# A change to a kernel

A Trainium2 kernel in raw Bass. Each change is traced through the code before it is run; then its result is given, and at the end why.

## The inputs

From the reference program:

~~~python
D_MODEL = 1024
BATCH = 1
SEQ = 512
DEPTH = 2
N_MIXERS = 2
N_MLA = (DEPTH + 1) // 2
N_HGRN = DEPTH // 2
MLA_HEADS = 8
MLA_Q_LORA = 512
MLA_KV_LORA = 256
MLA_NOPE = 128
MLA_ROPE = 64
MLA_V = 128
ROPE_BASE = 10000.0
ATTN_BLOCK = 128
HGRN_HEADS = 8
HGRN_DK = D_MODEL // HGRN_HEADS
HGRN_DV = D_MODEL // HGRN_HEADS
HGRN_CHUNK = 32
D_FF = 4 * D_MODEL
EPS = 1e-6
CHUNK = 64
Q_BLOCK = 128
A_HEADS = 8
A_LAT = 128
IDX_HEADS = 8
IDX_DIM = 64
TOPK_MAX = 256
A_Q_COLS = A_HEADS * A_LAT
A_IN_COLS = A_Q_COLS + A_LAT + IDX_HEADS * IDX_DIM + IDX_DIM + IDX_HEADS
B_HEADS = D_MODEL // 256
B_DK = D_MODEL // B_HEADS
B_DV = 2 * B_DK
B_IN_COLS = 2 * D_MODEL + 2 * (B_HEADS * B_DV)
D_FF_2 = 2816
CONV_W = 3
N_A = (DEPTH + N_MIXERS - 1) // N_MIXERS
N_B = DEPTH // N_MIXERS
_drawn_inputs = setup_inputs
def setup_inputs(seed=0):
    out = dict(first_inputs(seed))
    for name, value in second_inputs(seed + 1).items():
        if name != "x":
            out[name + "_2"] = value
    return out
def setup_inputs(seed=0):
    import zlib
    import numpy as np
    out = dict(_drawn_inputs(seed))
    spreads = {}
    factors = {'hgrn_lb_logits': 7.977,
     'norm_mix_g_2': 3.666,
     'norm_ffn_g_2': 5.184,
     'a_q_g_2': 8.0,
     'a_k_g_2': 8.0,
     'a_iq_g_2': 8.0,
     'a_ik_g_2': 8.0,
     'b_out_g_2': 8.0,
     'f_conv_b_2': 8.0}
    for name, (base, spread) in spreads.items():
        noise = np.random.default_rng([zlib.crc32(name.encode()), seed]).standard_normal(out[name].shape)
        drawn = base * np.exp(spread * noise) if base else spread * noise
        out[name] = __import__('jax').numpy.asarray(drawn.astype(out[name].dtype))
    for name, factor in factors.items():
        out[name] = (out[name] * factor).astype(out[name].dtype)
    return out
~~~

## The kernel

This version passes the check below. Parts that the changes do not touch are left out, as marked.

~~~python
from contextlib import ExitStack
import numpy as np
import concourse.bass as bass
from concourse import mybir
F32 = mybir.dt.float32
F32R = mybir.dt.float32r
I32 = mybir.dt.int32
ALU = mybir.AluOpType
ACT = mybir.ActivationFunctionType
P = 128
T = 512
TB = T // P
D = 1024
DC = D // P
RING = 4
# ... lines 16 to 19 left out
MLA_HEADS, MLA_Q, MLA_KV, MLA_NOPE, MLA_ROPE, MLA_V = 8, 512, 256, 128, 64, 128
# ... lines 21 to 68 left out
    def __init__(self, sem, per=1, credit=0):
        self.sem, self.per, self.credit = sem, per, credit
    def at(self, j, i=0):
        return self.sem, i * self.per + (j + 1 + self.credit)
class Slab:
    def __init__(self, kc, units, parts, across=False):
        self.kc, self.units, self.parts, self.across = kc, units, parts, across
        self.loads = len(parts(0))
class Stage:
    def __init__(self, before, turns, slabs):
        self.turns, self.slabs = turns, slabs
# ... lines 80 to 87 left out
        self.first, at = [], 0
# ... lines 89 to 98 left out
    def bank(self, j):
        return (self.base + j) % RING
    def done(self, j, i=0):
        return i * self.per + (self.base + j + 1)
# ... lines 103 to 112 left out
        last = min(self.before_last, self.slabs[-1].units) if self.turns > 1 else self.before_last
        return i * self.per + self.base - last
def turns(eng, n, body):
# ... lines 116 to 127 left out
def program(nc, x, positions, norm_gains, mla_w_in, mla_q_norm, mla_kv_norm, mla_w_uq, mla_w_ukv, mla_w_o, hgrn_w_in,
# ... lines 129 to 131 left out
    with ExitStack() as ctx:
        def sb(name, width, dt=F32, parts=P):
            return ctx.enter_context(nc.sbuf_tensor(name, [parts, width], dt))
        def sem(name):
            return ctx.enter_context(nc.semaphore(name))
        def signal(name, per=1, credit=0):
            return Signal(sem(name), per, credit)
# ... lines 139 to 141 left out
        def shared(name, per=1, turns=1):
            s, used = shared_sems.get(name) or (sem(name), 0)
            shared_sems[name] = s, used + per * turns
            return Signal(s, per, used)
        def tile(t, c, width=T):
            return t[:, bass.ds(c * width, width)]
        raw = [sb(f"raw{r}", SLAB) for r in range(2)]
        w_hi = [sb(f"w_hi{r}", DC * P, F32R) for r in range(RING)]
        w_lo = [sb(f"w_lo{r}", DC * P, F32R) for r in range(RING)]
        hT = sb("hT", DC * T)
        a_hi, a_lo = sb("a_hi", DC * T, F32R), sb("a_lo", DC * T, F32R)
        g_hi, g_lo = sb("g_hi", DC * T, F32R), sb("g_lo", DC * T, F32R)
        acc = sb("acc", DC * T)
# ... lines 155 to 159 left out
        ident, ones, ones_half = tab["ident"], tab["ones"], tab["ones_half"]
# ... lines 161 to 178 left out
        psum = [ctx.enter_context(nc.psum_tensor(f"proj{b}", [P, T], F32)) for b in range(RING)]
        aux = [ctx.enter_context(nc.psum_tensor(f"aux{b}", [P, T], F32)) for b in range(4)]
# ... lines 181 to 184 left out
        at = 0
# ... lines 186 to 224 left out
        def kpn(w):
            return w.rearrange("(k p) n -> p k n", p=P)
# ... lines 227 to 231 left out
        def stage(n, slabs):
            s = Stage(stages[-1] if stages else None, n, slabs)
            stages.append(s)
            return s
        w_in = kpn(mla_w_in[0])
        kr0 = MLA_Q + MLA_KV
        st_mla_in = stage(1, [plain(mla_w_in[0], width=P, col=lambda i, c=c: c * P) for c in range(2)] + [
            plain(mla_w_in[0], col=lambda i: 256),
            Slab(DC, 1, lambda i: [(64 * r, 64, w_in[:, :, kr0:kr0 + 64]) for r in range(2)]),
            plain(mla_w_in[0], col=lambda i: MLA_Q)])
        KR_UNIT, KV_UNIT = 4, 5
        uq = kpn(mla_w_uq[0])
# ... lines 244 to 251 left out
        ukv = kpn(mla_w_ukv[0])
# ... lines 253 to 256 left out
        def turn_slabs(t):
            q, k = ([Slab(kc, n, lambda i, a=a, parts=parts: parts(a)) for a in (t, t + 2)]
                    for kc, n, parts in ((MLA_Q // P, 3, uq_parts), (MLA_KV // P, 2, key_parts)))
            return [q[0], k[0], q[1], Slab(MLA_KV // P, 1, lambda i: value_parts(t), across=True), k[1]]
        st_mla = [stage(1, turn_slabs(t)) for t in range(0, MLA_HEADS, MLA_TURN)]
        PAIR, VALUES = 5, 8
        KEYS = (3, 4, 9, 10)
        def square_out(w):
            return stage(1, [plain(w, col=lambda i, c=c: c * 256) for c in range(4)])
        st_mla_o = square_out(mla_w_o[0])
        def mlp_stage(l):
            return stage(FF // D, [plain(mlp_w1[l], col=lambda i, c=c: i * D + c * 256) for c in range(4)]
                         + [plain(mlp_w2[l], k0=lambda i: i * DC, col=lambda i, c=c: c * 256) for c in range(4)])
        st_mlp = [mlp_stage(0)]
        hg_w = kpn(hgrn_w_in[0])
        st_hg = stage(HG_HEADS, [Slab(DC, 2, lambda i, a=a: [(128 * r, 128, hg_w[:, :, bass.ds(i * P + (a + r) * D, P)])
# ... lines 273 to 275 left out
        dsa_w = kpn(a_w_in_2[0])
# ... lines 277 to 280 left out
        st_dsa = stage(1, [
            plain(a_w_in_2[0], col=lambda i: o2),
            plain(a_w_in_2[0], width=P, col=lambda i: o2 + 2 * P),
            Slab(DC, 1, lambda i: [(0, IDX_KW, dsa_w[:, :, o3:o3 + IDX_KW]), (IDX_KW, P - IDX_KW, dsa_w[:, :, o3:o3 + P - IDX_KW])]),
            plain(a_w_in_2[0], width=P, col=lambda i: o2 + 3 * P),
            plain(a_w_in_2[0], width=P, col=lambda i: o1)]
            + [plain(a_w_in_2[0], col=lambda i, c=c: 256 * c) for c in range(4)])
        st_dsa_o = square_out(a_w_out_2[0])
        def ffn_stages(l):
            up = kpn(f_w_up_2[l])
            def blocks(n, first, size):
# ... lines 292 to 297 stand in the diff
            return [(blocks(full, 0, DC), 0, DC), (blocks(1, full * DC, FF2C - full * DC), full * DC, FF2C - full * DC)]
        st_ffn = [ffn_stages(0)]
        dq, dv = RET_HEADS * RET_DK, RET_HEADS * RET_DV
        def ret_slabs(part, h):
            w, v0 = b_w_in_2[0], 2 * dq
            if part == "qk":
                return [plain(w, col=lambda i, c=c: h(i) * RET_DK + c) for c in (0, dq)]
            if part == "out":
                return [plain(b_w_out_2[0], k0=lambda i: h(i) * (RET_DV // P), kc=RET_DV // P, width=512,
                              col=lambda i, c=c: 512 * c) for c in range(2)]
            if part == "v":
                return [Slab(DC // 2, 2, lambda i, k=k: [(0, RET_DV, kpn(w)[:, k:k + DC // 2, bass.ds(h(i) * RET_DV + v0, RET_DV)])],
                             across=True) for k in (0, DC // 2)]
            return [plain(w, col=lambda i, c=c: h(i) * RET_DV + v0 + dv + 256 * c) for c in range(2)]
        this, following, final = (lambda i: i), (lambda i: i + 1), (lambda i: RET_HEADS - 1)
        st_ret_qk = stage(1, ret_slabs("qk", this))
        st_ret = stage(RET_HEADS - 1, ret_slabs("v", this) + ret_slabs("g", this) + ret_slabs("qk", following)
                       + ret_slabs("out", this))
        st_ret_end = stage(1, ret_slabs("v", final) + ret_slabs("g", final) + ret_slabs("out", final))
        st_ffn.append(ffn_stages(1))
        loaded = [sem("loaded0"), sem("loaded1")]
        hi_split, lo_split = sem("hi_split"), sem("lo_split")
        unit_done = sem("unit_done")
        bank_free = [sem(f"bank_free{b}") for b in range(RING)]
        def raw_view(slot, s):
            if s.across:
                return raw[slot][:, 0:s.kc * T].rearrange("p (k n) -> p k n", k=s.kc)
            return raw[slot][:, 0:s.kc * s.units * P].rearrange("p (k n) -> p k n", k=s.kc)
        first_in, tables_in, rows_in, x_in = sem("first_in"), sem("tables_in"), sem("rows_in"), sem("x_in")
        norms_in, norms_turned, norms_ready = sem("norms_in"), sem("norms_turned"), sem("norms_ready")
        FIRST_TABLES = ("small", "ident", "ones")
        FIRST_IN, TABLES_IN = 16 * (1 + len(FIRST_TABLES)), 16 * (len(TABLE_WIDTH) - len(FIRST_TABLES) + 1)
        stored = sem("stored")
        turned = signal("turned")
        x_turned, h_ready = signal("x_turned"), signal("h_ready")
        sq_ready, sq_used = signal("sq_ready"), signal("sq_used")
        log_ready, rstd_ready = signal("log_ready"), signal("rstd_ready")
        setup = signal("setup")
        lb_exp = signal("lb_exp")
# ... lines 337 to 339 left out
        class Norm:
            squares = groups_done = 0
            def __init__(self, chunks, turns=1, groups=1, matrix=ones, size=None, bank=aux[0]):
                self.chunks, self.per, self.gper = chunks, chunks * groups, groups
                self.matrix, self.bank, self.size = matrix, bank, size or chunks * P
                self.base, self.gbase = Norm.squares, Norm.groups_done
                Norm.squares += turns * self.per
                Norm.groups_done += turns * groups
            def square(self, act, src, c, g=0, i=0):
                m, n = self.base + g * self.chunks + c, len(sq)
                before = m - n + 1 if c >= n else m - c
                if before > 0:
                    act.wait_ge(sq_used.sem, i * self.per + before)
# ... lines 353 to 369 left out
            def root(self, act, g=0, i=0, users=None, to=rstd):
# ... lines 371 to 374 left out
                act.activation(log_ms, self.bank[:], ACT.Ln, bias=eps, scale=1.0 / self.size).then_inc(log_ready.sem, 1)
# ... lines 376 to 444 left out
        class Split:
# ... lines 446 to 448 left out
            def free(self, dve, c, i=0):
                sem, value = self.low.at(c - 2 if c >= 2 else -1, i)
                if not isinstance(value, int) or value > 0:
                    dve.wait_ge(sem, value)
            def round(self, act, dst, c, i=0):
                act.wait_ge(*self.whole.at(c, i))
                act.copy(dst, self.tiles[c % 2]).then_inc(self.high.sem, 1)
            def rest(self, dve, dst, hi, c, i=0):
                dve.wait_ge(*self.high.at(c, i))
                dve.tensor_tensor(dst, self.tiles[c % 2], hi.bitcast(F32), ALU.subtract).then_inc(self.low.sem, 1)
        def open_unit(pe, st, j, i):
            pe.wait_ge(lo_split, st.done(j, i))
            if st.base + j >= RING:
                pe.wait_ge(bank_free[st.bank(j)], st.uses(j, i))
        def unit_chunk(pe, st, j, k, kc, hi, lo, k0=0, used=None):
            r = st.bank(j)
            w = slice(k * P, k * P + P)
            xh, xl = tile(hi, k0 + k), tile(lo, k0 + k)
# ... lines 467 to 469 left out
            if k == kc - 1:
                last.then_inc(unit_done, 1)
            elif used:
                last.then_inc(used.sem, 1)
        def unit(pe, st, j, kc, hi, lo, i=0, k0=0, ready=None):
# ... lines 475 to 479 left out
        def units_together(pe, st, js, pre, i):
            for j in js:
                open_unit(pe, st, j, i)
            for k in range(DC):
# ... lines 484 to 489 left out
                pe.wait_ge(*pre.low.at(k))
                for j in js:
                    r = st.bank(j)
                    last = pe.matmul(psum[r][:], w_hi[r][:, w], tile(a_lo, k), start=False, stop=k == DC - 1)
                    if k == DC - 1:
                        last.then_inc(unit_done, 1)
        def unit_pair(pe, st, j, kc, hi, lo, i, ready):
# ... lines 497 to 502 left out
            pe.wait_ge(*ready(kc - 1))
            for u in (j, j + 1):
                unit_chunk(pe, st, u, kc - 1, kc, hi, lo)
        def arrived(eng, st, j, i=0):
            eng.wait_ge(unit_done, st.done(j, i))
# ... lines 508 to 510 left out
        def emptied(eng, st, j, i=0):
            eng.wait_ge(bank_free[st.bank(j)], st.uses(j, i) + 1)
        class LateNorm:
# ... lines 514 to 519 left out
            def act(self, act, h_at, to=rstd):
                for c in range(DC):
                    act.wait_ge(*h_at(c))
# ... lines 523 to 530 left out
            def rest(self, dve, c, src=lambda c: tile(hT, c)):
                dve.wait_ge(*self.high.at(c))
                dve.scalar_tensor_tensor(tile(a_lo, c), src(c), self.column(c), tile(a_hi, c).bitcast(F32),
                                         ALU.mult, ALU.subtract).then_inc(self.low.sem, 1)
# ... lines 535 to 546 left out
        class PostNorm:
# ... lines 548 to 554 left out
            def dve(self, dve, then=None):
                dve.wait_ge(*self.norm.ready())
                for c in range(DC + 1):
                    if c < DC:
# ... lines 559 to 563 left out
                        dve.tensor_tensor(tile(hT, c), tile(hT, c), self.scaled_in, ALU.add).then_inc(self.added.sem, 1)
                    if c >= 1 and then:
                        then.rest(dve, c - 1)
        class Attention:
# ... lines 568 to 608 left out
            def dve(self, dve, i, bias, out_lo, out_hi):
                for s in range(self.n + 6):
                    if s < self.n:
                        w, r = self.keys(s), slice(s % RING, s % RING + 1)
                        dve.wait_ge(*self.scores.at(s, i))
                        plain_wait(dve, s % RING)
# ... lines 615 to 633 left out
            def act(self, act, i, out_hi):
                for s in range(self.n + 5):
                    t = s - 3
                    if 0 <= t < self.n:
                        w = self.keys(t)
                        act.wait_ge(*self.turned.at(t, i))
                        act.copy(self.pt[t % 2][:, 0:w], self.t_bank(t, i)[:, 0:w]).then_inc(self.turned_out.sem, 1)
# ... lines 641 to 648 left out
                    if s >= 5 and s - 5 == hh * TB + TB - 1:
                        act.wait_ge(*self.out.at(hh, i))
                        act.copy(out_hi(hh), self.o_bank(hh, i)[:]).then_inc(self.out_hi.sem, 1)
# ... lines 652 to 677 left out
        class Mlp:
# ... lines 679 to 701 left out
            def act(self, act, h_at):
                self.pre.act(act, h_at)
                act.activation(self.factor, log_ms, ACT.Exp, scale=-1.0).then_inc(self.factor_ready.sem, 1)
                def block(i):
                    for j in range(DC):
                        emptied(act, self.st, j, i)
                        self.split.free(act, j, i)
                        act.activation(self.square[j % 2], self.relu[j % 2],
                                       ACT.Square).then_inc(self.split.whole.sem, 1)
                        act.wait_ge(*self.split.whole.at(j, i))
                        act.copy(tile(g_hi, j), self.square[j % 2]).then_inc(self.split.high.sem, 1)
# ... lines 713 to 717 left out
            def dve(self, dve, then=None):
                self.pre.adds(dve)
                def block(i, first, last):
                    for j in range(DC + 1):
# ... lines 722 to 729 left out
                        if j >= 1:
                            dve.wait_ge(*self.split.high.at(j - 1, i))
                            dve.tensor_tensor(tile(g_lo, j - 1), self.square[(j - 1) % 2],
                                              tile(g_hi, j - 1).bitcast(F32), ALU.subtract).then_inc(self.split.low.sem, 1)
                    if first:
                        dve.wait_ge(*self.factor_ready.at(0))
                    for m in range(DC):
                        bank = arrived(dve, self.st, DC + m, i)
                        if first:
                            dve.tensor_tensor(tile(acc, m), bank[:], self.factor, ALU.mult).then_inc(*taken(self.st, DC + m))
                        else:
                            dve.tensor_tensor(tile(acc, m), bank[:], tile(acc, m), ALU.add).then_inc(*taken(self.st, DC + m))
# ... lines 742 to 748 left out
        class OutProj:
# ... lines 750 to 765 left out
            def act(self, act):
                for m in range(DC):
                    bank = arrived(act, self.st, m)
                    self.post.norm.square(act, bank[:], m)
                    act.copy(tile(acc, m), bank[:]).then_inc(*taken(self.st, m))
# ... lines 771 to 797 left out
        hg_o = signal("hg_o")
        hg_squares, hg_log, hg_rstd = r_square, r_log, r_col
        hg_ytok = tmp[1]
        hg_summed, hg_logged, hg_rooted, hg_scaled, hg_y_turned = (
            signal(f"hg_{n}") for n in ("summed", "logged", "rooted", "scaled", "y_turned"))
        first_halves, half_high = signal("first_halves"), signal("half_high")
        s_hg = Split(1, HG_HEADS)
        post_hg = PostNorm(40, tile(F, 7))
        out_hg = OutProj(st_hg_o, g_hi, g_lo, post_hg)
# ... lines 807 to 813 left out
        idx_rel = [tile(F, 18), tile(F, 19), tile(acc, 6), tile(acc, 7)]
# ... lines 815 to 817 left out
        n_iq = Norm(3, size=IDX_DIM, bank=aux[3])
        n_ik = Norm(1, matrix=ones_half, size=IDX_DIM)
        n_iq_last = Norm(1, size=IDX_DIM, bank=aux[3])
        n_key = Norm(1, bank=aux[2])
        idx_ready, key_gained, key_ready = signal("idx_ready", 2), signal("key_gained"), signal("key_ready")
        c_turned, c_ready = signal("c_turned"), signal("c_ready")
        wi_ready, wi_scaled = signal("wi_ready"), signal("wi_scaled")
        r_sums, r_ready, r_factors = (signal(n) for n in ("r_sums", "r_ready", "r_factors"))
        rel_ready, rel_taken, rel_scaled, rel_first, rel_added = (
            signal(n) for n in ("rel_ready", "rel_taken", "rel_scaled", "rel_first", "rel_added"))
        dsa_bias_ready = signal("dsa_bias_ready")
        DSA_TURN = 4
        DSA_COLS = DSA_TURN * TB
        n_dq = Norm(DSA_TURN, groups=DSA_HEADS // DSA_TURN, size=DSA_LAT, bank=aux[2])
        q_ln_ready, q_rough_ready = (signal(f"q_{n}_ready", DSA_HEADS // DSA_TURN) for n in ("ln", "rough"))
        q_step = signal("q_step", 5)
# ... lines 834 to 840 left out
        class Ffn:
            def __init__(self, l):
                self.l = l
                self.pre = LateNorm("ffn", DC * l, tile(F, 14), load=l == 1)
                self.u = [[tile(F, 6 + 2 * s + r) for r in range(2)] for s in range(2)]
                self.x = [[aux[2 * s + r][:] for r in range(2)] for s in range(2)]
                self.parts = []
                for k, (st, first, size) in enumerate(st_ffn[l]):
                    self.parts.append((st, first, size, Split(size, st.turns), shared("ffn_tap2", 2 * size, st.turns),
# ... lines 850 to 855 stand in the diff
            def pe(self, pe):
                for st, first, size, split, *_ in self.parts:
                    def block(i, start):
                        start = start and first == 0
                        if start:
                            unit(pe, st, 0, DC, a_hi, a_lo, i, ready=self.pre.low.at)
                            unit(pe, st, 1, DC, a_hi, a_lo, i)
# ... lines 863 to 868 stand in the diff
                    turns_from(pe, st.turns, block)
            def act(self, act, h_at):
                self.pre.act(act, h_at)
                l = self.l
                for st, first, size, split, tap2, tap1, tap0, silu in self.parts:
                    def block(i):
                        for j in range(size):
                            for s in range(2):
                                c = i * DC + first + j + s * FF2C
                                u = self.u[s][j % 2]
                                emptied(act, st, 2 * j + s, i)
                                act.activation(u, self.x[s][j % 2], ACT.Identity, bias=conv_col(l, 3, c),
                                               scale=conv_col(l, 2, c)).then_inc(tap2.sem, 1)
                                if s == 0:
                                    act.wait_ge(*tap0.at(2 * j, i))
# ... lines 884 to 889 stand in the diff
                l = self.l
                for st, first, size, split, tap2, tap1, tap0, silu in self.parts:
                    def block(i):
                        def rest(j):
                            dve.wait_ge(*split.high.at(j, i))
                            dve.tensor_tensor(tile(g_lo, j), self.x[1][j % 2], tile(g_hi, j).bitcast(F32),
                                              ALU.subtract).then_inc(split.low.sem, 1)
                        for j in range(size):
                            for s in range(2):
# ... lines 899 to 903 left out
                                for k in (1, 0):
                                    back = 2 - k
                                    dve.wait_ge(*(tap2 if k else tap1).at(n, i))
                                    dve.scalar_tensor_tensor(
                                        u[:, back:T], x[:, 0:T - back], conv_col(l, k, i * DC + first + j + s * FF2C),
                                        u[:, back:T], ALU.mult, ALU.add).then_inc((tap1 if k else tap0).sem, 1)
                            dve.wait_ge(*silu.at(j, i))
                            dve.wait_ge(*tap0.at(2 * j + 1, i))
# ... lines 912 to 917 stand in the diff
                                              ALU.add).then_inc(*taken(st, 2 * size + m))
                            if first and then and m >= 1:
                                then.dve_paced(dve, m - 1)
                    turns(dve, st.turns, block)
                if then:
                    then.dve_paced(dve, DC - 1)
        ffn = [Ffn(0)]
        pre_ret = LateNorm("mix", DC, tile(F, 14), load=True)
        ret_factor = tab["scan_keep"]
        ret_factors = signal("ret_factors", 4)
        ret_q, ret_k = [tile(F, 6), tile(F, 7)], [tile(F, 8), tile(F, 9)]
        ret_vtok = F[:, 10 * T:14 * T]
        ret_gate = [tile(F, 14 + m) for m in range(4)]
        ret_squares = tile(F, 18)
        ret_s = [tile(acc, j) for j in range(TB)]
        ret_raw = [tile(acc, 4 + m) for m in range(4)]
        RV = RET_DV // P
        ret_part, ret_qk_ready = signal("ret_part", 4), signal("ret_qk_ready", 4)
        ret_v_done = signal("ret_v_done", TB - 1)
        ret_cols_turned = signal("ret_cols_turned")
        ret_scores, ret_s_ready = signal("ret_scores", TB), signal("ret_s_ready", TB)
        ret_o, ret_raw_ready, ret_y = signal("ret_o", RV), signal("ret_raw_ready", RV, credit=1), signal("ret_y", RV)
        ret_late_gate = signal("ret_late_gate", 2)
# ... lines 941 to 947 stand in the diff
            sp.dma_start(norm_rows, norm_load).then_inc(norms_in, 16)
            sp.dma_start(acc[:].rearrange("p (t d) -> p t d", t=TB),
                         x.rearrange("a (t p) d -> p (a t) d", p=P)).then_inc(x_in, 16)
            def row_parts():
                for dst, src in row_loads:
                    sp.dma_start(dst, src).then_inc(rows_in, 16)
            def late_tables():
                for k in TABLE_WIDTH:
                    if k not in FIRST_TABLES:
                        dst = {"ret_cos": ret_cos, "ret_sin": ret_sin, "ret_decay": ret_decay}.get(k) or tab[k]
                        sp.dma_start(dst[:], tables[k]).then_inc(tables_in, 16)
                sp.dma_start(hg_mask[:], hg_mask_dram).then_inc(tables_in, 16)
            for st in stages:
                def load(i):
                    for q, s in enumerate(st.slabs):
                        if st.slab_base + q == 2:
                            row_parts()
                        if st.slab_base + q == 3:
                            late_tables()
                        if st.slab_base + q >= 2:
                            sp.wait_ge(lo_split, st.raw_free(q, i))
                        v = raw_view(st.slot(q), s)
# ... lines 970 to 979 stand in the diff
            def rel_sums(b):
                w = (b + 1) * P
                for h in range(IDX_HEADS):
                    r = (b - 1) * IDX_HEADS + h
                    pool.wait_ge(*rel_scaled.at(r - IDX_HEADS))
                    if h:
# ... lines 986 to 995 left out
            def q_refine(g):
                s = slice(g * DSA_COLS, (g + 1) * DSA_COLS)
# ... lines 998 to 1013 left out
            for st in stages:
                def split(i):
                    for q, s in enumerate(st.slabs):
                        pool.wait_ge(loaded[st.slot(q)], st.loaded(q, i))
                        v = raw_view(st.slot(q), s)
                        for m in range(s.units):
                            j = st.first[q] + m
                            r = st.bank(j)
                            halves_apart = st is st_hg_o and j == RING
                            if halves_apart:
                                pool.wait_ge(*first_halves.at(0))
                            elif st.base + j >= RING:
                                pool.wait_ge(unit_done, st.done(j - RING, i))
                            pool.tensor_tensor(pool_carrier[:], zero, zero, ALU.add)
                            kc = DC if s.across else s.kc
                            if s.across:
# ... lines 1030 to 1035 left out
                            if n:
                                first = pool.tensor_scalar(hi[:, 0:n], src[:, 0:n], 1.0, 0.0, ALU.mult, ALU.add)
                            if halves_apart:
                                first.then_inc(half_high.sem, 1)
                                pool.wait_ge(*half_high.at(0))
                                pool.tensor_tensor(lo[:, 0:n], src[:, 0:n], hi[:, 0:n].bitcast(F32), ALU.subtract)
                                pool.wait_ge(unit_done, st.done(j - RING, i))
                            pool.tensor_scalar(hi[:, n:], src[:, n:], 1.0, 0.0, ALU.mult, ALU.add).then_inc(hi_split, 1)
                            pool.wait_ge(hi_split, st.done(j, i))
                            if n and not halves_apart:
                                pool.tensor_tensor(lo[:, 0:n], src[:, 0:n], hi[:, 0:n].bitcast(F32), ALU.subtract)
                            pool.tensor_tensor(lo[:, n:], src[:, n:], hi[:, n:].bitcast(F32),
                                               ALU.subtract).then_inc(lo_split, 1)
# ... lines 1049 to 1058 left out
        def _(act):
# ... lines 1060 to 1089 left out
            def mla_heads(st, i):
                def copied(j, dst):
                    bank = arrived(act, st, j)
                    act.copy(dst, bank[:]).then_inc(*taken(st, j))
# ... lines 1094 to 1099 left out
                act.copy(vtok[TB - 1], aux[TB - 1][:]).then_inc(*taken(st, VALUES))
# ... lines 1101 to 1108 left out
            def hg_silu(j, x, done, i, f=ACT.Silu):
                emptied(act, st_hg, j, i)
                act.activation(x, x, f).then_inc(done.sem, 1)
# ... lines 1112 to 1123 left out
            def hg_turned(i):
                act.wait_ge(*hg_v_turned.at(0, i))
                act.copy(hg_v, aux[2][:]).then_inc(hg_v_ready.sem, 1)
                act.wait_ge(*hg_k_turned.at(0, i))
                act.copy(hg_kT, aux[1][:]).then_inc(hg_kT_ready.sem, 1)
# ... lines 1129 to 1185 left out
            for g in range(3):
                emptied(act, st_dsa, IQ_UNIT[g])
                n_iq.square(act, idx_q[g], g)
                if g == 1:
                    act.wait_ge(*r_sums.at(0))
                    act.activation(r_log[:], r_cols, ACT.Ln, bias=eps, scale=1.0 / D).then_inc(r_ready.sem, 1)
# ... lines 1192 to 1194 left out
            act.copy(wi_tok[:], wi_cols).then_inc(wi_ready.sem, 1)
# ... lines 1196 to 1223 left out
            def q_take(q):
# ... lines 1225 to 1228 left out
                act.copy(tile(acc, q), bank[:]).then_inc(*taken(st_dsa, Q0 + q))
            for h in range(IDX_HEADS):
                rel_relu(IDX_HEADS + h)
                rel_scale(IDX_HEADS + h)
                if h == 4:
                    act.wait_ge(*c_turned.at(0))
                    act.copy(dsa_c, aux[2][:]).then_inc(c_ready.sem, 1)
# ... lines 1236 to 1254 left out
            def ret_head(st, i, h, last):
# ... lines 1256 to 1260 left out
                for m in range(RV):
                    act.wait_ge(*ret_o.at(m, h))
                    n_ret.square(act, aux[2 + m % 2][:], m, h)
                    act.copy(ret_raw[m], aux[2 + m % 2][:]).then_inc(ret_raw_ready.sem, 1)
# ... lines 1265 to 1275 left out
        def _(dve):
# ... lines 1277 to 1290 left out
            dve.tensor_copy(cols[:, 0:NORMS], psum[3][:, 0:NORMS]).then_inc(norms_ready, 1)
            dve.wait_ge(norms_ready, 1)
            for c in range(DC + 1):
                if c < DC:
                    dve.wait_ge(*x_turned.at(c))
                    dve.tensor_copy(tile(hT, c), x_turn(c)).then_inc(h_ready.sem, 1)
# ... lines 1297 to 1344 left out
            def rotate(st, j, dst, done):
# ... lines 1346 to 1353 left out
                dve.tensor_tensor(dst, tmp[0], tmp[1], ALU.add).then_inc(done.sem, 1)
# ... lines 1355 to 1365 left out
            dve.wait_ge(*s_c.low.at(5))
# ... lines 1367 to 1499 left out
            for m in range(DC):
                bank = arrived(dve, st_dsa_o, m)
                dve.tensor_tensor(tile(hT, m), bank[:], tile(hT, m), ALU.add).then_inc(*taken(st_dsa_o, m))
# ... lines 1503 to 1528 left out
            def ret_head(st, i, h, last):
# ... lines 1530 to 1569 left out
                def rest(m):
                    s_ret.rest(dve, tile(g_lo, m), tile(g_hi, m), m, h)
# ... lines 1572 to 1593 left out
            def ret_out(st, j, i, then=None):
                for m in range(DC):
                    bank = arrived(dve, st, j + m, i)
                    dve.tensor_tensor(tile(hT, m), bank[:], tile(hT, m), ALU.add).then_inc(*taken(st, j + m))
# ... lines 1598 to 1600 left out
                    then.dve_paced(dve, DC - 1)
            ret_rotate(st_ret_qk, 0, 0, 0)
            with dve.Fori(0, RET_HEADS - 1) as i:
                ret_head(st_ret, i, i, False)
                ret_rotate(st_ret, 8, i, i + 1)
                ret_out(st_ret, 12, i)
# ... lines 1607 to 1615 stand in the diff
            pe.wait_ge(norms_in, 16)
            pe.transpose(psum[3][:, 0:NORMS], norm_rows, ident[0:NORMS, 0:NORMS]).then_inc(norms_turned, 1)
            pe.wait_ge(x_in, 16)
            for c in range(DC):
                if c >= len(x_bank):
                    pe.wait_ge(*pre_mla.low.at(c - len(x_bank)))
                for b in range(TB):
                    last = pe.transpose(x_turn(c)[:, b * P:b * P + P], acc[:, b * D + c * P:b * D + c * P + P], ident[:])
                last.then_inc(x_turned.sem, 1)
            unit(pe, st_mla_in, 0, DC, a_hi, a_lo, ready=pre_mla.low.at)
# ... lines 1626 to 1628 left out
            for k, (rows_t, n, c0) in enumerate(row_tiles):
                pe.transpose(aux[2 + k // 3][:, k % 3 * P:k % 3 * P + n], rows_t[0:n, :], ident[0:n, 0:n]).then_inc(turned.sem, 1)
# ... lines 1631 to 1640 left out
            def mla_heads(st, i):
                def values():
                    pe.wait_ge(lo_split, st.done(VALUES))
                    r, kc = st.bank(VALUES), MLA_KV // P
                    for b in range(TB):
                        for k in range(kc):
                            w = slice(k * T, (k + 1) * T)
                            xh, xl = (tile(g, MLA_Q // P + k)[:, b * P:b * P + P] for g in (g_hi, g_lo))
                            pe.matmul(aux[b][:], xh, w_hi[r][:, w], start=k == 0, stop=False)
                            pe.matmul(aux[b][:], xl, w_hi[r][:, w], start=False, stop=False)
                            done = pe.matmul(aux[b][:], xh, w_lo[r][:, w], start=False, stop=k == kc - 1)
                        done.then_inc(unit_done if b == TB - 1 else mla_v_done.sem, 1)
                for j in range(st.per):
                    if i and j == RING - 1:
# ... lines 1655 to 1657 left out
                    elif j not in KEYS:
                        unit(pe, st, j, MLA_Q // P, g_hi, g_lo, ready=s_c.low.at if j == 0 else None)
                        if i == 0 and j == 0:
                            n_ckv.sum(pe, 1)
                    else:
                        unit(pe, st, j, MLA_KV // P, g_hi, g_lo, k0=MLA_Q // P,
                             ready=(lambda k: s_c.low.at(4 + k)) if j == KEYS[0] else None)
                pe.wait_ge(*q_rope_ready.at(1, i))
                pe.wait_ge(*k_rope_ready.at(1))
                emptied(pe, st, st.per - 2)
# ... lines 1668 to 1869 left out
            def ret_head(st, i, h, last):
                def values(j):
                    pe.wait_ge(lo_split, st.done(j, i))
                    r = st.bank(j)
                    for b in range(TB):
# ... lines 1875 to 1877 left out
                        for k in (0, 1):
                            w = slice(k * RET_DV, (k + 1) * RET_DV)
                            xh, xl = tile(a_hi, 2 * j + k)[:, t], tile(a_lo, 2 * j + k)[:, t]
                            pe.matmul(psum[bank][:], xh, w_hi[r][:, w], start=j == 0 and k == 0, stop=False)
                            pe.matmul(psum[bank][:], xl, w_hi[r][:, w], start=False, stop=False)
                            done = pe.matmul(psum[bank][:], xh, w_lo[r][:, w], start=False, stop=j == RV - 1 and k == 1)
                        if j == RV - 1 and b < TB - 1:
                            done.then_inc(ret_v_done.sem, 1)
                    done.then_inc(unit_done, 1)
                def scores(b):
                    w = T - b * P
# ... lines 1889 to 1891 left out
                    for c in range(2):
                        done = pe.matmul(aux[b % 2][:, 0:w], ret_k[c][:, b * P:b * P + P], ret_q[c][:, b * P:T],
                                         start=c == 0, stop=c == 1)
                    done.then_inc(ret_scores.sem, 1)
# ... lines 1896 to 1899 left out
                for m in range(2 if last else RV):
# ... lines 1901 to 1904 left out
                    elif 1 <= m <= 2 and not last:
                        scores(m + 1)
                pe.wait_ge(*ret_raw_ready.at(-1, h))
                for m in range(RV):
                    if m >= 2:
                        pe.wait_ge(*ret_raw_ready.at(m - 2, h))
                    for b in range(TB):
                        if m == 0:
                            emptied(pe, st, b, i)
                            pe.wait_ge(*ret_s_ready.at(b, h))
                        e = b * RET_DV + m * P
                        done = pe.matmul(aux[2 + m % 2][:, b * P:T], ret_vtok[:, e:e + P], ret_s[b][:, 0:T - b * P],
                                         start=b == 0, stop=b == TB - 1, skip_group_check=True)
                    done.then_inc(ret_o.sem, 1)
# ... lines 1919 to 1922 left out
            def ret_out(st, j, i, h, paired=False):
                if paired:
                    unit_pair(pe, st, j, RV, g_hi, g_lo, i, lambda k: s_ret.low.at(k, h))
                for m in range(2 if paired else 0, DC):
                    unit(pe, st, j + m, RV, g_hi, g_lo, i,
                         ready=(lambda k: s_ret.low.at(k, h)) if m == 0 else None)
            with pe.Fori(0, RET_HEADS - 1) as i:
                ret_head(st_ret, i, i, False)
                for j in range(8, 12):
                    unit(pe, st_ret, j, DC, a_hi, a_lo, i)
                ret_out(st_ret, 12, i, i)
# ... lines 1934 to 1949 stand in the diff
        "f_w_up_2", "f_conv_w_2", "f_conv_b_2", "f_w_down_2"]
def kernel(**inputs):
    import concourse.bacc as bacc
    from concourse.bass_utils import run_bass_kernel_spmd as run
    nc = bacc.Bacc("TRN2", target_bir_lowering=False, num_devices=1)
    arrays = {}
# ... lines 1956 to 1962 left out
    out = nc.dram_tensor("out_0", (1, T, D), F32, kind="ExternalOutput").ap()
# ... lines 1964 to 1966 left out
~~~

## The check

Each version is built for the chip and then run in the instruction-level simulator with its race detector on. The run must end, and the outputs must be finite and agree with the reference within bounds. A version can fail by a data race, a semaphore race, a deadlock, NaN or inf, wrong values, a read of memory that it has not written, or a refusal by the build. The simulator fills memory that was never written with NaN and refuses most reads of bytes that still belong to an earlier tile. The race detector takes semaphore waits and drains, with what follows from them, as order. Queue order serves between TensorE's matmuls and transposes, except in the row-tile case below; on another engine it does not order a compute instruction's write after an earlier compute instruction's read, whatever the distance. It also counts as data races, when nothing orders them, two engines on one PSUM bank and 32-partition quadrant, reads included; two matmuls from different row tiles of one tiling mode into one bank and quadrant; and two Pool instructions in which different Q7 cores both read or both write the same 16 partitions, the cores being counted from each operand's start partition. A wait on an engine's compute instruction covers its earlier compute instructions. Most reads of SBUF or PSUM bytes last written under another tensor's name are refused, padding included.

## Change 1, to the kernel above

~~~diff
--- before.py
+++ after.py
@@ -292,6 +292,10 @@
                 pairs = [Slab(DC, 2, lambda i, j=j: [(0, P, up[:, :, bass.ds(i * D + (first + j) * P, P)]),
                                                      (P, P, up[:, :, bass.ds(i * D + FF2 + (first + j) * P, P)])])
                          for j in range(size)]
+                if l == 1 and first:
+                    down = kpn(f_w_down_2[l])
+                    return stage(n, pairs + [Slab(kc, kc // 2, lambda i, k=first + k, kc=kc, c=c: [(0, T, down[:, k:k + kc, c:c + T])],
+                                                  across=True) for c in (0, T) for k, kc in ((0, 4), (4, size - 4))])
                 return stage(n, pairs + [plain(f_w_down_2[l], k0=lambda i: i * DC + first, kc=size,
                                                col=lambda i, c=c: c * 256) for c in range(4)])
             full = FF2C // DC
@@ -850,6 +854,54 @@
                                        shared("ffn_tap1", 2 * size, st.turns), shared("ffn_tap0", 2 * size, st.turns),
                                        shared("ffn_silu", size, st.turns)))
                 self.last = st_ffn[l][-1]
+            def by_token(self, first):
+                return self.l == 1 and first > 0
+            def out_bank(self, st, size, n, b):
+                return aux[b] if n else psum[st.bank(2 * size - RING + b)]
+            def out_arrived(self, eng, st, size, n, b):
+                if b < TB - 1:
+                    eng.wait_ge(*out_done.at(n * (TB - 1) + b))
+                else:
+                    eng.wait_ge(unit_done, st.done(2 * size + (n + 1) * (size // 2) - 1))
+                return self.out_bank(st, size, n, b)
+            def down_by_token(self, pe, st, size, split):
+                before, _, size_before, *_ = self.parts[0]
+                for c in range(DC):
+                    emptied(pe, before, 2 * size_before + c, before.turns - 1)
+                for n in range(2):
+                    for b in range(TB):
+                        if n == 0:
+                            emptied(pe, st, 2 * size - RING + b)
+                        elif b == 0:
+                            pe.wait_ge(*split.low.at(size - 1))
+                        for q in range(TB):
+                            at = (n * TB + q) * T + b * P
+                            pe.matmul(self.out_bank(st, size, n, b)[:, q * P:q * P + P], hT[:, at:at + P], ident[:],
+                                      start=q == 0, stop=False, is_transpose=True, skip_group_check=True)
+                    for u in range(size // 2):
+                        j = 2 * size + n * (size // 2) + u
+                        last = u == size // 2 - 1
+                        pe.wait_ge(lo_split, st.done(j))
+                        def products(b, k):
+                            w = slice(k * T, k * T + T)
+                            xh, xl = (tile(g, 2 * u + k)[:, b * P:b * P + P] for g in (g_hi, g_lo))
+                            o, r = self.out_bank(st, size, n, b), st.bank(j)
+                            pe.matmul(o[:], xh, w_hi[r][:, w], start=False, stop=False, skip_group_check=True)
+                            pe.matmul(o[:], xl, w_hi[r][:, w], start=False, stop=False, skip_group_check=True)
+                            done = pe.matmul(o[:], xh, w_lo[r][:, w], start=False, stop=last and k == 1, skip_group_check=True)
+                            if k == 1 and b == TB - 1:
+                                done.then_inc(unit_done, 1)
+                            elif k == 1 and last:
+                                done.then_inc(out_done.sem, 1)
+                        if n == 0:
+                            for k in range(2):
+                                pe.wait_ge(*split.low.at(2 * u + k))
+                                for b in range(TB):
+                                    products(b, k)
+                        else:
+                            for b in range(TB):
+                                for k in range(2):
+                                    products(b, k)
             def h_at(self, c):
                 st, _, size = self.last
                 return bank_free[st.bank(2 * size + c)], st.uses(2 * size + c) + 1
@@ -863,6 +915,9 @@
                             self.pre.norm.sum(pe)
                         for j in range(2 if start else 0, 2 * size):
                             unit(pe, st, j, DC, a_hi, a_lo, i)
+                        if self.by_token(first):
+                            self.down_by_token(pe, st, size, split)
+                            return
                         unit_pair(pe, st, 2 * size, size, g_hi, g_lo, i, lambda c: split.low.at(c, i))
                         for m in range(2, DC):
                             unit(pe, st, 2 * size + m, size, g_hi, g_lo, i)
@@ -884,6 +939,11 @@
                                     act.activation(self.x[0][j % 2], u, ACT.Silu).then_inc(silu.sem, 1)
                             act.wait_ge(*split.whole.at(j, i))
                             act.copy(tile(g_hi, j), self.x[1][j % 2]).then_inc(split.high.sem, 1)
+                        if self.by_token(first):
+                            for n in range(2):
+                                for b in range(n, TB, n + 1):
+                                    bank = self.out_arrived(act, st, size, n, b)
+                                    act.copy(acc[:, bass.ds(b * D + n * T, T)], bank[:]).then_inc(act_out.sem, 1)
                     turns(act, st.turns, block)
             def dve(self, dve, then=None):
                 dve.wait_ge(*self.pre.norm.ready())
@@ -912,6 +972,11 @@
                             dve.tensor_tensor(self.x[1][j % 2], self.x[0][j % 2], self.u[1][j % 2],
                                               ALU.mult).then_inc(split.whole.sem, 1)
                         rest(size - 1)
+                        if self.by_token(first):
+                            for b in range(0, TB, 2):
+                                bank = self.out_arrived(dve, st, size, 1, b)
+                                dve.tensor_copy(acc[:, bass.ds(b * D + T, T)], bank[:]).then_inc(dve_out.sem, 1)
+                            return
                         for m in range(DC):
                             bank = arrived(dve, st, 2 * size + m, i)
                             dve.tensor_tensor(tile(hT, m), bank[:], tile(hT, m),
@@ -941,7 +1006,7 @@
         n_ret = PairedNorm(RET_HEADS, RET_DV, ret_squares)
         s_ret = Split(RV, RET_HEADS)
         ffn.append(Ffn(1))
-        out_turned, out_ready = signal("out_turned"), signal("out_ready")
+        out_done, act_out, dve_out = signal("out_done"), signal("act_out"), signal("dve_out")
         block = ctx.enter_context(nc.Block())
         @block.sync
         def _(sp):
@@ -970,10 +1035,15 @@
                         for c, n, src in s.parts(i):
                             sp.dma_start(v[:, :, c:c + n], src).then_inc(loaded[st.slot(q)], 16)
                 turns(sp, st.turns, load)
-            for b in range(TB):
-                sp.wait_ge(*out_ready.at(2 * b + 1))
-                sp.dma_start(out.rearrange("a t d -> (a t) d")[b * P:b * P + P, :], acc[:, b * D:b * D + D]).then_inc(stored, 16)
-            sp.wait_ge(stored, 16 * TB)
+            for n in range(2):
+                for b in range(TB):
+                    if n and b % 2 == 0:
+                        sp.wait_ge(*dve_out.at(b // 2))
+                    else:
+                        sp.wait_ge(*act_out.at(TB + b // 2 if n else b))
+                    sp.dma_start(out.rearrange("a t d -> (a t) d")[b * P:b * P + P, n * T:n * T + T],
+                                 acc[:, b * D + n * T:b * D + n * T + T]).then_inc(stored, 16)
+            sp.wait_ge(stored, 16 * 2 * TB)
         @block.gpsimd
         def _(pool):
             pool.wait_ge(first_in, FIRST_IN)
@@ -1607,9 +1677,6 @@
             ret_head(st_ret_end, 0, RET_HEADS - 1, True)
             ret_out(st_ret_end, 8, 0, ffn[1].pre)
             ffn[1].dve(dve)
-            for k in range(2 * TB):
-                dve.wait_ge(*out_turned.at(k))
-                dve.tensor_copy(acc[:, k * T:k * T + T], aux[k % 4][:]).then_inc(out_ready.sem, 1)
         @block.tensor
         def _(pe):
             pe.wait_ge(first_in, FIRST_IN)
@@ -1934,16 +2001,6 @@
             ret_head(st_ret_end, 0, RET_HEADS - 1, True)
             ret_out(st_ret_end, 8, 0, RET_HEADS - 1, True)
             ffn[1].pe(pe)
-            for c in range(DC):
-                pe.wait_ge(*ffn[1].h_at(c))
-            for k in range(2 * TB):
-                b = k // 2
-                if k >= 4:
-                    pe.wait_ge(*out_ready.at(k - 4))
-                for q in range(4):
-                    c = k % 2 * 4 + q
-                    last = pe.transpose(aux[k % 4][:, q * P:q * P + P], hT[:, c * T + b * P:c * T + b * P + P], ident[:])
-                last.then_inc(out_turned.sem, 1)
 _INS = ["x", "positions", "norm_gains", "mla_w_in", "mla_q_norm", "mla_kv_norm", "mla_w_uq", "mla_w_ukv", "mla_w_o",
         "hgrn_w_in", "hgrn_lb_logits", "hgrn_o_norm", "hgrn_w_o", "mlp_w1", "mlp_w2", "norm_mix_g_2", "norm_ffn_g_2",
         "a_w_in_2", "a_q_g_2", "a_k_g_2", "a_iq_g_2", "a_ik_g_2", "a_w_out_2", "b_w_in_2", "b_out_g_2", "b_w_out_2",
~~~

### Trace

1. Hunks in order.
 - `blocks`: the tail stage of layer 1 gets four `across` down slabs in place of four `plain` ones.
 - `Ffn`: new `by_token`, `out_bank`, `out_arrived`, `down_by_token`, touching psum[0..3], aux[0..3], hT, g_hi/g_lo, w_hi/w_lo, unit_done and out_done.
 - `pe`: calls it and returns.
 - `act`: copies psum or aux into acc, raising act_out.
 - `dve`: copies aux into acc, raising dve_out, and returns before the hT adds.
 - Signals: two removed, three added.
 - SP: eight stores instead of four.
 - The last two hunks remove the DVE copies and the PE transposes at the end.

2. Stage arithmetic. D_FF_2 = 2816 gives FF2C = 22, so full = 2, and the tail has first = 16, size = 6, one turn. The pairs give 6 slabs and 12 units. The new slabs are (c=0, kc=4), (c=0, kc=2), (c=512, kc=4), (c=512, kc=2), with 2, 1, 2, 1 units. Units 12..14 belong to n=0 and 15..17 to n=1, 18 in all; slabs remain 10. The code's `j = 2 * size + n * (size // 2) + u` gives 12, 13, 14, then 15, 16, 17. These match.

3. Does each unit hold the chunks that the products use? Raw columns for kc=4 are 4*512 = 2048, cut into units of 1024, which are two chunks of 512. Unit u=0 has chunks 16, 17; u=1 has 18, 19; u=2, from the kc=2 slab, has 20, 21. The product takes `tile(g, 2 * u + k)` with w columns k*512, so g tiles 0..5 pair with chunks 16..21. Both slab shapes exist already: `Slab(DC // 2, 2, ..., across=True)` for retention values and `Slab(MLA_KV // P, 1, ..., across=True)` for MLA. Lines 1030 to 1035, the across split, are left out, but both shapes go through them. The lambda defaults bind k, kc and c per trip.

4. Weight ring. Pool waits `unit_done, st.done(j - RING)`: unit 12 waits for 8, unit 16 for 12. PE waits `lo_split, st.done(j)` and increments unit_done exactly once per unit, at k=1 and b=3 in both loop orders. For n=0 the order is k outer, b inner, so (k=1, b=3) is last; for n=1 it is b outer, again last. The increment therefore follows every read of that slot. No cycle appears: unit 16 needs only unit 12, which PE finishes without it.

5. PSUM for n=0. `psum[st.bank(2 * size - RING + b)]` is the banks of units 8..11, four distinct banks. Could DVE still be reading them? `emptied(pe, st, 2 * size - RING + b)` waits for bank_free of units 8..11, which are the last pair units, j=4 and 5. ACT's pair work reads `self.x`, which is aux, after that release. No later unit calls open_unit, so the missing bank_free increments for units 12..17 leave nobody waiting.

6. Accumulation bits. Transpose q=0 has start=True, clearing the bank's bits and writing columns 0..127; q=1..3 have start=False, find clear bits, and overwrite and set. The Trainium skill's PSUM page says an fp32 transpose sets its bits, while narrower ones do not. hT, ident and the bank are F32. The later products with start=False thus add onto hT's transpose. Had every transpose used start=True, only the last 128 columns would have kept bits; here one start per bank avoids that. Operand order matches `pe.transpose(..., hT..., ident)`: data stationary, identity moving. No printed line calls `pe.matmul` with `is_transpose`; skip_group_check is already used.

7. Is hT final when read? The column is `(n * TB + q) * T + b * P`: chunk 4n+q, token block b, placed at q*128 within half n. Writers are DVE's adds in part 0, released by `taken` on the hT add itself. PE waits `emptied(pe, before, 16 + c, 1)` for c = 0..7, the last turn. DVE's by-token return skips further hT adds. The removed h_at waits pointed at units 12..19 of the tail, which no longer exist; their consumer was removed with them.

8. aux for n=1. The last users are ACT's Silu write, DVE's multiply, ACT's `act.copy(tile(g_hi, j), self.x[1][j % 2])`, and DVE's rest(5) reading aux[3]. PE waits `split.low.at(size - 1)`, index 5, raised by rest(5), which itself waited for high(5). That covers the earlier instructions on both engines. The n=0 loop has already waited low 0..5 as well, so g tiles are ready for n=1.

9. Readers. out_done receives b=0,1,2 for n=0 (values 1..3) and for n=1 (4..6). `out_done.at(n * 3 + b)` agrees. For b=3 the waits are unit_done of 14 and 17. In n=0 the last write to bank b is (u=2, k=1, b), exactly the signalled one; in n=1 it is (u=2, b, k=1), the same. ACT reads psum[*] and aux[1], aux[3]; DVE reads aux[0], aux[2]; PE does not return to any of them. No shared-bank overlap remains.

10. acc contents. ACT writes tiles 0, 2, 4, 6, then 3, 7; DVE writes tiles 1, 5. The latest earlier printed users are ret_s in tiles 0..3, read by PE, and ret_raw in tiles 4..7, written by ACT. Both engines wait on a PE instruction issued after all retention matmuls, and that PE instruction itself waited for low(5) on DVE, so DVE's older reads are ordered as well, even for DVE's own overwrite of tile 5. The DVE lines that read ret_raw are left out; any of them precedes rest(5).

11. SP. act_out values: n=0 at 0..3, then b=1 at 4 and b=3 at 5; SP uses `TB + b // 2`, that is 4 and 5. dve_out: 0 and 1. Each store reads acc columns b*1024 + n*512, width 512, partition = token, into the matching rows and columns. Eight stores sum to 128 = 16*2*4.

12. Build. Net one more semaphore; the total cannot be formed from the printed lines. `out_done` is bound before the methods run. The moving width of 512 fp32 fills one bank, and stationary is 128 columns. Raw fits at 2048 columns, as retention already uses.

13. Weighing. No fault was found. The riskiest new access is PE overwriting aux and psum under ACT and DVE; `pe.wait_ge(*split.low.at(size - 1))` and `emptied(pe, st, 2 * size - RING + b)` close it. Residual doubt lies in the one extra semaphore, the `is_transpose` call and the hidden Stage lines. The forecast is a pass.

Verdict before the run: it passes the check (chance of passing: 85 in 100).

### Result

The version passed the check. It also gave the right result on a Trainium2 chip.

## Why change 1 passed

A near version failed with a data race:

~~~text
PsumBankConflict: PSUM bank conflict (core 0): Activation READ(aux0) and the earlier DVE READ(aux0) both use PSUM bank 4, partitions 0-31, and nothing orders them: the earlier instruction is DVE instruction #1823 and engine Activation is only synchronized with DVE instructions through #1822.
Prior Instruction I-8596 : DVE TensorCopy wait:S[out_done]>=4 out=[dt.float32@acc_set+768:[[4096, 128], [1, 256]]] in=[dt.float32@aux0_set+256:[[512, 128], [1, 256]]]  update:S[dve_out]++1
Current Instruction I-5017 : ACT TensorCopy wait:S[out_done]>=4 out=[dt.float32@acc_set+512:[[4096, 128], [1, 256]]] in=[dt.float32@aux0_set:[[512, 128], [1, 256]]]  update:S[act_out]++1
~~~

From that version to this one:

~~~diff
--- before.py
+++ after.py
@@ -942,8 +942,7 @@
                         if self.by_token(first):
                             for n in range(2):
-                                w = T // (n + 1)
-                                for b in range(TB):
+                                for b in range(n, TB, n + 1):
                                     bank = self.out_arrived(act, st, size, n, b)
-                                    act.copy(acc[:, bass.ds(b * D + n * T, w)], bank[:, 0:w]).then_inc(act_out.sem, 1)
+                                    act.copy(acc[:, bass.ds(b * D + n * T, T)], bank[:]).then_inc(act_out.sem, 1)
                     turns(act, st.turns, block)
             def dve(self, dve, then=None):
@@ -975,7 +974,7 @@
                         rest(size - 1)
                         if self.by_token(first):
-                            for b in range(TB):
+                            for b in range(0, TB, 2):
                                 bank = self.out_arrived(dve, st, size, 1, b)
-                                dve.tensor_copy(acc[:, bass.ds(b * D + T + T // 2, T // 2)], bank[:, T // 2:T]).then_inc(dve_out.sem, 1)
+                                dve.tensor_copy(acc[:, bass.ds(b * D + T, T)], bank[:]).then_inc(dve_out.sem, 1)
                             return
                         for m in range(DC):
@@ -1039,7 +1038,8 @@
             for n in range(2):
                 for b in range(TB):
-                    sp.wait_ge(*act_out.at(n * TB + b))
-                    if n:
-                        sp.wait_ge(*dve_out.at(b))
+                    if n and b % 2 == 0:
+                        sp.wait_ge(*dve_out.at(b // 2))
+                    else:
+                        sp.wait_ge(*act_out.at(TB + b // 2 if n else b))
                     sp.dma_start(out.rearrange("a t d -> (a t) d")[b * P:b * P + P, n * T:n * T + T],
                                  acc[:, b * D + n * T:b * D + n * T + T]).then_inc(stored, 16)
~~~

The place most easily broken is the n=1 evacuation, where ACT and DVE both empty aux banks after waits on PE's `out_done` and `unit_done` signals. The PSUM skill page and the message give the rule: two engines on one bank and 32-partition quadrant need an order, two reads included, and disjoint columns do not help.

The near version split each n=1 bank by columns. Its ACT loop `for b in range(TB)` read `bank[:, 0:w]` with w = 256, and its DVE loop `for b in range(TB)` read `bank[:, T // 2:T]`. The message names that pair: both instructions wait `S[out_done]>=4`, the n=1, b=0 signal, then read aux0 at offset 256 (DVE) and offset 0 (ACT), with nothing between them.

This version splits by whole bank. `for b in range(n, TB, n + 1)` gives ACT b = 1, 3 when n=1, and `for b in range(0, TB, 2)` gives DVE b = 0, 2. In n=0 only ACT reads, from the psum banks. Earlier use of aux is ordered before PE's n=1 transposes by `pe.wait_ge(*split.low.at(size - 1))`. The page measured such read pairs raising the collision error on trn2; the near version itself was not run on a chip.

The trace in hindsight. Step 9 decided it: ACT on aux[1] and aux[3], DVE on aux[0] and aux[2], and the waits 4 to 6 recounted correctly.

Step 6 is false in one remark, "No printed line calls `pe.matmul` with `is_transpose`": the change's own line in `down_by_token` does so. Its bit argument holds: one start=True per bank, then fp32 transposes that set their bits.

Step 7 is false where it says that units 12..19 of the tail "no longer exist": by step 2's own count units 12..17 do exist, and only 18 and 19 are gone. The `h_at` waits had to go because nothing raises bank_free for units 12..17 any more, as step 5 says.

The counts of 18 units, 10 slabs, 8 stores and 128 recount correctly. Steps 3 (the across split), 10 (DVE reads of ret_raw) and 13 (Stage) rested on left-out lines. The pass settles the `is_transpose` call, the semaphore space and the Stage counts for this build, and the chip run gave the right result.

To carry over. When two engines share the evacuation of PSUM results, check that they divide it by bank or quadrant rather than by columns of one bank, since unordered reads of one bank and quadrant conflict too.
